# Two-layer encoder with neighbourhood attention, Hyena convolution and product-key experts

A Trainium2 kernel in raw Bass, and a series of changes to it. Each change is traced through the code, then its result is given.

For each of `DEPTH` layers the sync engine streams 328 weight tiles through a four-slot `ring`. The scalar engine copies each tile's high part into `w_hi`, gpsimd or the vector engine subtracts it to get `w_lo`, and the tensor engine builds every product with a weight tile from three matmuls over these parts. In the expert stage the vector engine sorts scores and forms routing slots while the tensor engine contracts `u_tile` after `u_tile` and the scalar engine writes their gelus into `experts`. One-hot products then give routing weights per group of four tokens, the vector engine multiplies them into `experts`, and `v_tile` sums the result. Counting semaphores order all of it; `Signal.at` offsets a wait by a fixed number of increments per layer.

## The inputs

The reference program's inputs, by name, type and shape:

~~~text
x: float32 [1, 256, 1024]
norm1_g: float32 [2, 1024]
w_in: float32 [2, 1024, 5120]
gate_b: float32 [2, 2, 1024]
na_q_g: float32 [2, 64]
na_k_g: float32 [2, 64]
na_rpb: float32 [2, 8, 15, 31]
hy_conv_w: float32 [2, 3, 1536]
hy_conv_b: float32 [2, 1536]
hy_w1: float32 [2, 33, 64]
hy_b1: float32 [2, 64]
hy_freq: float32 [2, 64]
hy_w2: float32 [2, 64, 64]
hy_b2: float32 [2, 64]
hy_w3: float32 [2, 64, 1024]
hy_bias: float32 [2, 512]
w_up_na: float32 [2, 512, 1024]
w_up_hy: float32 [2, 512, 1024]
w_out: float32 [2, 1024, 1024]
norm2_g: float32 [2, 1024]
peer_wq: float32 [2, 1024, 2048]
peer_subkeys: float32 [2, 8, 2, 128, 128]
peer_u: float32 [2, 16384, 1024]
peer_v: float32 [2, 16384, 1024]
~~~

## The kernel

This version passes the check below. Parts that the changes do not touch are left out, as marked.

~~~python
import math
from contextlib import ExitStack
import numpy as np
import concourse.bass as bass
from concourse import mybir
from concourse.alu_op_type import AluOpType as ALU
P = 128
D = 1024
S = 256
DEPTH = 2
GRID_W = 64
ROWS = S // GRID_W
NH = 8
HD = 64
KR_MAX = 8
KW = 16
HW = 512
BANDS = 16
POS = 1 + 2 * BANDS
FFN = 64
PH = 8
NK = 128
TOPK = 16
EPS = 1e-6
KT = D // P
TT = S // P
RING = 4
HT = D // 2
T_QK, T_V, T_HY, T_GATE = 0, 8, 12, 24
T_UP, T_OUT, T_WQ, T_U = 40, 48, 56, 72
T_VT = T_U + NK
TILES = T_VT + NK
GROUPS = TILES // RING
AHEAD = 2
SORTED = 52
ROUTED = 60
TOK = 4
TGROUPS = S // TOK
LATE = NK - ROUTED
C_G1, C_G2, C_GB, C_QG, C_KG, C_CW, C_CB = 0, 8, 16, 32, 33, 34, 70
N_COLS = 82
F32 = mybir.dt.float32
BF16 = mybir.dt.bfloat16
F32R = mybir.dt.float32r
U32 = mybir.dt.uint32
ACT = mybir.ActivationFunctionType
AX = mybir.AxisListType.X
POOL_TILES = T_VT
LOWEST = -3.0e38
MAGIC = 1.5 * 2.0 ** 23
TWO_PI_HI = 6.28125
TWO_PI_LO = 2.0 * math.pi - TWO_PI_HI
PI_BELOW = 3.1415925
class Signal:
    def __init__(self, sem, per_layer):
        self.sem, self.per_layer = sem, per_layer
    def at(self, layer, count):
        return layer * self.per_layer + count
def encoder_kernel(nc, x_in, stream, subkeys, cols, ffn_cols, w1_in, w2_in, w3_in, skip_in, rpb_in,
                   pos_in, dft_in, decay_in, spread_in, mask_in, mats_in, iota_in, out):
    ctx = ExitStack()
    with ctx:
        def sb(name, shape, dt=F32):
            return ctx.enter_context(nc.sbuf_tensor(name, shape, dt))
        def sem(name):
            return ctx.enter_context(nc.semaphore(name))
        def sig(name, per_layer):
            return Signal(sem(name), per_layer)
        arena = sb("arena", [P, NK * S])
        ring = sb("ring", [P, RING, D])
        xT = sb("xT", [P, KT, S])
        act_hi = sb("act_hi", [P, KT, S], F32R)
        act_lo = sb("act_lo", [P, KT, S], F32R)
        w_hi = sb("w_hi", [P, 2 * AHEAD, HT], F32R)
        w_lo = sb("w_lo", [P, 2 * AHEAD, HT], F32R)
        e_hi = sb("e_hi", [P, AHEAD, S], F32R)
        e_lo = sb("e_lo", [P, AHEAD, S], F32R)
        mats = sb("mats", [P, 3, P])
        iota = sb("iota", [P, P])
        iota_k = sb("iota_k", [P, TOPK])
        eps_col = sb("eps_col", [P, 1])
        iota_t = sb("iota_t", [P, NK, TOK], BF16)
        all_cols = sb("all_cols", [P, DEPTH, N_COLS])
        col = sb("col", [P, N_COLS])
        half_gate_b = sb("half_gate_b", [P, 16])
        norm_tmp = sb("norm_tmp", [P, 3, S])
        soft = sb("soft", [P, 2, 3, TT])
        slotT = sb("slotT", [P, 5, S], BF16)
        table_dummy = sb("table_dummy", [P, 1])
        w_rest = sb("w_rest", [P, P])
        onehot_i = sb("onehot_i", [P, 2, NK, TOK], BF16)
        onehot_j = sb("onehot_j", [P, NK, TOK], BF16)
        weighted_j = sb("weighted_j", [P, 2, 3, NK, TOK], BF16)
        bank = [ctx.enter_context(nc.psum_tensor(f"bank{i}", [P, 512], F32)) for i in range(8)]
# ... lines 95 to 219 left out
        expd_ready = sig("expd_ready", 1)
        slots_ready = sig("slots_ready", 1)
        slotT_done = sig("slotT_done", TT)
        route_done = sig("route_done", 1)
        onehot_ready = sig("onehot_ready", TGROUPS)
        g_done = sig("g_done", TGROUPS)
        g_used = sig("g_used", TGROUPS)
# ... lines 227 to 234 left out
        def _(sp):
            def load(n, slot):
                sp.dma_start(ring[:, slot, :], stream[bass.ds(n, 1), :, :].rearrange("a p n -> (a p) n")
                             ).then_inc(ring_full[slot].sem, 16)
            def refill(turn, slot):
                for half in range(2):
                    sp.wait_ge(lo_ready[half].sem, turn * RING + (slot + 1 - RING))
                load(turn * RING + slot, slot)
            def layer_loads(l):
                at = bass.ds(l, 1)
                def small(signal, dst, src):
                    sp.dma_start(dst, src).then_inc(signal.sem, 16)
                def offsets(r):
                    qt, p0 = r // 2, (r % 2) * GRID_W
                    small(tables_in, bias[p0:p0 + GRID_W, :, qt, :].rearrange("c h (k n) -> c h k n", k=ROWS),
                          rpb_in[at, :, :, ROWS - 1 - r:2 * ROWS - 1 - r, :].rearrange("a c h k n -> (a c) h k n"))
# ... lines 251 to 265 left out
                for r in range(ROWS):
                    refill(l * GROUPS + 2, r % RING)
                    offsets(r)
                with sp.Fori(l * GROUPS + 3, (l + 1) * GROUPS) as turn:
                    for slot in range(RING):
                        refill(turn, slot)
# ... lines 272 to 274 left out
            for slot in range(RING):
                load(slot, slot)
            with sp.Fori(0, DEPTH - 1) as l:
                layer_loads(l)
                for slot in range(RING):
# ... lines 280 to 284 left out
        def low_parts(eng, l, i, tile, halves=(0, 1)):
            for half in halves:
                eng.wait_ge(hi_ready.sem, hi_ready.at(l, i * (2 * RING) + (2 * tile + half + 1)))
                part_ = 2 * (tile % AHEAD) + half
                eng.tensor_tensor(w_lo[:, part_, :], ring[:, tile % RING, half * HT:(half + 1) * HT],
                                  w_hi[:, part_, :].bitcast(F32), ALU.subtract).then_inc(lo_ready[half].sem, 1)
        @block.gpsimd
        def _(pool):
            with pool.Fori(0, DEPTH) as l:
                with pool.Fori(0, POOL_TILES // RING) as i:
                    pool.wait_ge(layer_chain, l + 1)
                    for s in range(RING):
                        low_parts(pool, l, i, s)
                def expert_low(i, n):
                    pool.wait_ge(e_hi_ready.sem, e_hi_ready.at(l, i * RING + (n + 1)))
                    pool.tensor_tensor(e_lo[:, n % AHEAD, :], experts[:, bass.ds(i * RING + n, 1), :].rearrange(
                        "p a t -> p (a t)"), e_hi[:, n % AHEAD, :].bitcast(F32), ALU.subtract
                        ).then_inc(e_lo_ready.sem, 1)
# ... lines 303 to 305 left out
                def v_low(i, n):
                    expert_low(i, n + AHEAD)
                    low_parts(pool, l, i, T_VT + n + AHEAD, [1])
                with pool.Fori(0, NK // RING - 1) as i:
                    for s in range(RING):
                        v_low(i, s)
# ... lines 312 to 314 left out
        def _(act):
# ... lines 316 to 328 left out
            with act.Fori(0, DEPTH) as l:
                n_split = [0]
                def split_next():
                    n = n_split[0]
                    n_split[0] += 1
                    high_parts(l, 0, n)
                act.drain()
                act.sem_clear(act_chain)
                def link(ins):
                    steps[0] += 1
                    ins.then_inc(act_chain, 1)
                    act.wait_ge(act_chain, steps[0])
                def root(tmp, src, n, done):
                    nc.scalar.activation(tmp[0:n, 0, :], src, ACT.Sqrt, bias=eps_col[0:n, :]).then_inc(done, 1)
                def load_table(function):
                    nc.scalar.activation(table_dummy[:, :], eps_col[:, :], function)
                def tile_wait(tile):
                    assert n_split[0] == tile + AHEAD
                    split_next()
                def copy_tile(tile, m, dst):
                    tile_wait(tile)
                    nc.scalar.activation(dst, bank[m % 4][:, 0:S], ACT.Copy).then_inc(tile_copied.sem, 1)
                def square(n, b):
                    two = slice(2 * b, 2 * b + 2)
                    nc.scalar.activation(squares[:, two, :], xT[:, two, :], ACT.Square).then_inc(sq_ready.sem, 1)
                def norm_root(n):
                    load_table(ACT.Sqrt)
                    act.wait_ge(ms_done.sem, ms_done.at(l, n))
                    root(norm_tmp, bank[3][:, 0:S], P, root_ready.sem)
                def norm_high(n):
                    for b in range(KT // 2):
                        act.wait_ge(h_made.sem, h_made.at(l, (n - 1) * (KT // 2) + b + 1))
                        nc.scalar.activation(act_hi[:, 2 * b:2 * b + 2, :], hT[:, 2 * b:2 * b + 2, :], ACT.Copy
                                             ).then_inc(h_hi_ready.sem, 1)
# ... lines 363 to 375 left out
                def hyena_in(n):
                    copy_tile(T_HY + n, 8 + n, u_pad[:, n, 1:S + 1])
                def sine(n, dst):
                    act.wait_ge(arg_ready.sem, arg_ready.at(l, n))
                    nc.scalar.activation(dst[0:FFN, :], arg[0:FFN, :], ACT.Sin).then_inc(sin_done.sem, 1)
# ... lines 381 to 398 left out
                def gate(m):
                    tile_wait(T_GATE + m)
                    nc.scalar.activation(gates[:, m, :], bank[m % 4][:, 0:S], ACT.Tanh, scale=0.5,
                                         bias=half_gate_b[:, m:m + 1]).then_inc(tile_copied.sem, 1)
# ... lines 403 to 407 left out
                                                    accum_out=soft[:, h % 2, 1, qt:qt + 1])
                        if qt == 0:
                            link(last)
                    last.then_inc(exp_done.sem, 1)
                head_exp(0)
                head_exp(1)
                for h in range(NH):
                    gate(2 * h)
                    act.wait_ge(pT_done.sem, pT_done.at(l, h + 1))
                    nc.scalar.activation(probs_T[:, h % 2, :, :], bank[6][:, :].rearrange(
                        "p (k q) -> p k q", k=TT), ACT.Copy).then_inc(pT_ready.sem, 1)
                    gate(2 * h + 1)
                    if h + 2 < NH:
                        head_exp(h + 2)
                for tt in range(TT):
                    act.wait_ge(zt_done.sem, zt_done.at(l, tt + 1))
                    nc.scalar.activation(z_tok[:, tt, :], bank[4 + tt][:, :], ACT.Copy).then_inc(zt_ready.sem, 1)
                for n in range(T_UP, T_OUT):
                    tile_wait(n)
                for m in range(8):
                    if m < 7:
                        tile_wait(T_OUT + m)
                    if m % 2:
                        act.wait_ge(out_used.sem, out_used.at(l, m + 1))
                        square(2, m // 2)
                tile_wait(T_OUT + 7)
                act.dma_start(subk[:, :, :], subkeys[bass.ds(l, 1)].rearrange("a p m n -> (a p) m n")
                              ).then_inc(subk_in.sem, 16)
                norm_root(2)
                norm_high(2)
                with act.Fori(0, (T_U - T_WQ) // RING) as w:
                    for s in range(RING):
                        high_parts(l, w, T_WQ + s + AHEAD)
                        nc.scalar.activation(q2T[:, bass.ds(w * RING + s, 1), :].rearrange("p a t -> p (a t)"),
                                             bank[s % 4][:, 0:S], ACT.Copy).then_inc(tile_copied.sem, 1)
                for n in range(8):
                    tt, g = n // 4, n % 4
                    act.wait_ge(score_done.sem, score_done.at(l, n + 1))
                    nc.scalar.activation(s_all[:, tt, g * 512:(g + 1) * 512], bank[4 + g][:, :], ACT.Copy
                                         ).then_inc(score_copied.sem, 1)
                def gelus(first, count):
                    with act.Fori(0, count // RING) as i:
                        for s in range(RING):
                            high_parts(l, i, T_U + first + s + AHEAD)
                            nc.scalar.activation(experts[:, bass.ds(i * RING + (first + s), 1), :].rearrange(
                                "p a t -> p (a t)"), bank[s % 2][:, 0:S], ACT.Gelu_apprx_tanh
                                ).then_inc(gelu_done.sem, 1)
                def expert_high(i, n):
                    nc.scalar.activation(e_hi[:, n % AHEAD, :], experts[:, bass.ds(i * RING + n, 1), :].rearrange(
                        "p a t -> p (a t)"), ACT.Copy).then_inc(e_hi_ready.sem, 1)
                def late_gelu(i, n):
                    high_parts(l, i, T_U + ROUTED + n + AHEAD)
                    if n >= 2:
                        act.wait_ge(late_stored.sem, late_stored.at(l, i * RING + (n - 1)))
                    nc.scalar.activation(fresh[:, n % 2, :], bank[n % 2][:, 0:S], ACT.Gelu_apprx_tanh
                                         ).then_inc(gelu_done.sem, 1)
                load_table(ACT.Gelu_apprx_tanh)
                gelus(0, SORTED - RING)
                act.wait_ge(best_ready.sem, best_ready.at(l, 1))
                nc.scalar.activation(expd[:, :, :], expd[:, :, :], ACT.Exp).then_inc(expd_ready.sem, 1)
                load_table(ACT.Gelu_apprx_tanh)
                gelus(SORTED - RING, ROUTED - SORTED + RING)
                act.wait_ge(route_done.sem, route_done.at(l, 1))
                for n in range(RING):
                    late_gelu(0, n)
                with act.Fori(0, LATE // RING - 2) as i:
                    for s in range(RING):
                        late_gelu(i, RING + s)
                for n in range(LATE - RING, LATE):
                    if n == LATE - 1:
                        act.wait_ge(g_used.sem, g_used.at(l, TGROUPS))
                        expert_high(0, 0)
                    late_gelu(0, n)
                expert_high(0, 1)
                def v_parts(i, n):
                    act.wait_ge(tile_done.sem, tile_done.at(l, i * RING + (T_VT + n + 1)))
                    expert_high(i, n + AHEAD)
                    high_parts(l, i, T_VT + n + AHEAD)
                for n in range(RING):
                    if n == 1:
                        act.wait_ge(late_stored.sem, late_stored.at(l, LATE))
                    v_parts(0, n)
                with act.Fori(0, NK // RING - 2) as i:
                    for s in range(RING):
                        v_parts(i, RING + s)
                for n in range(NK - RING, NK - AHEAD):
                    v_parts(0, n)
        @block.vector
        def _(dve):
            count = [0]
            V = nc.vector
            V.memset(eps_col[:, :], EPS)
            for b in range(KT // 2):
                dve.wait_ge(x_loaded[b], 16)
                V.drain().then_inc(trunk_in.sem, 1)
            dve.wait_ge(consts_in, 32)
            V.tensor_copy(iota_k[:, :], iota[:, 0:TOPK])
            V.tensor_copy(iota_t[:, :, :], iota[:, :].unsqueeze(2).to_broadcast([P, NK, TOK]))
            V.drain().then_inc(layer_chain, 1)
            with dve.Fori(0, DEPTH) as l:
                dve.drain()
                dve.sem_clear(dve_chain)
                def link(ins):
                    count[0] += 1
                    ins.then_inc(dve_chain, 1)
                    dve.wait_ge(dve_chain, count[0])
                def refine(tmp, src, n):
                    y0, t, y = tmp[0:n, 1, :], tmp[0:n, 0, :], tmp[0:n, 2, :]
                    link(V.reciprocal(y0, tmp[0:n, 0, :]))
                    link(V.scalar_tensor_tensor(t, y0, -0.5, y0, ALU.mult, ALU.mult))
                    link(V.scalar_tensor_tensor(t, src, EPS, t, ALU.add, ALU.mult))
                    return V.scalar_tensor_tensor(y, t, 1.5, y0, ALU.add, ALU.mult)
                def norm(n, gain):
                    dve.wait_ge(root_ready.sem, root_ready.at(l, n))
                    link(refine(norm_tmp, bank[3][:, 0:S], P))
                    first = (n - 1) * (KT // 2)
                    for b in range(KT // 2 + 1):
                        if b < KT // 2:
                            for k in (2 * b, 2 * b + 1):
# ... lines 527 to 534 left out
                def two_parts(src, k, n):
                    link(V.tensor_copy(act_hi[:, k:k + n, :], src))
                    return V.tensor_tensor(act_lo[:, k:k + n, :], src, act_hi[:, k:k + n, :].bitcast(F32),
                                           ALU.subtract)
# ... lines 539 to 560 left out
                def normalise_qk(n):
                    dve.wait_ge(spread_done.sem, spread_done.at(l, n + 1))
                    gain = C_QG if n < 2 else C_KG
                    V.scalar_tensor_tensor(qk_n[:, 2 * n:2 * n + 2, :].rearrange("p a t -> p (a t)"),
                                           qk_raw[:, 2 * n:2 * n + 2, :].rearrange("p a t -> p (a t)"),
                                           col[:, gain:gain + 1], bank[4 + n % 2][:, :], ALU.mult, ALU.mult
                                           ).then_inc(qk_ready.sem, 1)
# ... lines 568 to 645 left out
                def gated_attention(m):
                    dve.wait_ge(tile_done.sem, tile_done.at(l, T_UP + m // 2 + 1))
                    V.scalar_tensor_tensor(merged[:, m, :], gates[:, m, :], 1.0, bank[m % 4][:, 0:S],
                                           ALU.add, ALU.mult).then_inc(up_used.sem, 1)
                def gated_hyena(m):
                    dve.wait_ge(tile_done.sem, tile_done.at(l, T_UP + 4 + m // 2 + 1))
                    link(V.scalar_tensor_tensor(prod[:, m % 2, 0:S], gates[:, 8 + m, :], 1.0, bank[m % 4][:, 0:S],
                                                ALU.add, ALU.mult))
                    V.tensor_tensor(merged[:, m, :], merged[:, m, :], prod[:, m % 2, 0:S], ALU.add
                                    ).then_inc(up_used.sem, 1)
                def merged_parts(k):
                    dve.wait_ge(up_used.sem, up_used.at(l, 8 + k + 2))
                    two_parts(merged[:, k:k + 2, :], k, 2).then_inc(merged_split.sem, 1)
# ... lines 659 to 687 left out
                taken = [0]
                with dve.Fori(0, TT) as tt:
                    dve.drain()
                    dve.sem_clear(route_chain)
                    def step(ins):
                        taken[0] += 1
                        ins.then_inc(route_chain, 1)
                        dve.wait_ge(route_chain, taken[0])
                    dve.wait_ge(score_copied.sem, tt * 4 + score_copied.at(l, 4))
                    step(V.tensor_copy(s_cur[:, :, :].rearrange("p a b -> p (a b)"),
                                       s_all[:, bass.ds(tt, 1), :].rearrange("p a b -> p (a b)")))
                    for m in range(2 * PH):
                        step(V.max(top_s[:, m, 0:8], s_cur[:, m, :]))
                        V.max_index(top_i[:, m, 0:8], top_s[:, m, 0:8], s_cur[:, m, :])
                        step(V.match_replace(s_rest[:, m, :], top_s[:, m, 0:8], s_cur[:, m, :], LOWEST))
                        step(V.max(top_s[:, m, 8:16], s_rest[:, m, :]))
                        V.max_index(top_i[:, m, 8:16], top_s[:, m, 8:16], s_rest[:, m, :])
                    sides = top_s[:, :, :].rearrange("p (h s) k -> p h s k", s=2)
                    wide = [P, PH, TOPK, TOPK]
                    step(V.tensor_tensor(cand[:, :, :, :], sides[:, :, 0, :].unsqueeze(3).to_broadcast(wide),
                                         sides[:, :, 1, :].unsqueeze(2).to_broadcast(wide), ALU.add))
                    for h in range(PH):
                        c = cand[:, h, :, :].rearrange("p a b -> p (a b)")
                        b0, b1 = best_s[:, h * TOPK:h * TOPK + 8], best_s[:, h * TOPK + 8:h * TOPK + 16]
                        step(V.max(b0, c))
                        V.max_index(best_i[:, h, 0:8], b0, c)
                        step(V.match_replace(cand_rest[:, h, :], b0, c, LOWEST))
                        step(V.max(b1, cand_rest[:, h, :]))
                        step(V.max_index(best_i[:, h, 8:16], b1, cand_rest[:, h, :]))
                    flat_i = best_i[:, :, :].rearrange("p h k -> p (h k)")
                    V.tensor_scalar(rank[:, 0, :], flat_i, 4, None, ALU.logical_shift_right)
                    step(V.tensor_scalar(rank[:, 1, :], flat_i, TOPK - 1, None, ALU.bitwise_and))
                    V.tensor_copy(rank_f[:, :, :], rank[:, :, :])
                    V.tensor_copy(best_all[:, bass.ds(tt, 1), :].rearrange("p a k -> p (a k)"), best_s[:, :])
                    step(V.tensor_copy(top_if[:, :, :, :].rearrange("p h s k -> p (h s) k"), top_i[:, :, :]))
                    for side in range(2):
                        shape3 = [P, PH * TOPK, TOPK]
                        step(V.tensor_tensor(pick[:, :, :], rank_f[:, side, :].unsqueeze(2).to_broadcast(shape3),
                                             iota_k[:, :].unsqueeze(1).to_broadcast(shape3), ALU.is_equal))
                        pick4 = pick[:, :, :].rearrange("p (h k) a -> p h k a", h=PH)
                        step(V.tensor_tensor(pick4, pick4,
                                             top_if[:, :, side, :].unsqueeze(2).to_broadcast(wide), ALU.mult))
                        step(V.tensor_reduce(slots[:, bass.ds(tt, 1), side, :].rearrange("p a k -> p (a k)"),
                                             pick[:, :, :], AX, ALU.add))
                best_v = best_all[:, :, :].rearrange("p t (h k) -> p (t h) k", k=TOPK)
                expd_v = expd[:, :, :].rearrange("p t (h k) -> p (t h) k", k=TOPK)
                shape = [P, TT * PH, TOPK]
                V.tensor_tensor(expd_v, best_v, best_v[:, :, 0:1].to_broadcast(shape), ALU.subtract
                                ).then_inc(best_ready.sem, 1)
                dve.wait_ge(expd_ready.sem, expd_ready.at(l, 1))
                den = top_if[:, :, :, :].rearrange("p a b c -> p (a b c)")
                link(V.tensor_reduce(den[:, 0:16], expd_v, AX, ALU.add))
                link(V.reciprocal(den[:, 16:32], den[:, 0:16]))
                for tt in range(TT):
                    ins = V.tensor_tensor(slots[:, tt, 2, :].rearrange("p (h k) -> p h k", k=TOPK),
                                          expd[:, tt, :].rearrange("p (h k) -> p h k", k=TOPK),
                                          den[:, 16 + 8 * tt:24 + 8 * tt].unsqueeze(2).to_broadcast([P, PH, TOPK]),
                                          ALU.mult)
                ins.then_inc(slots_ready.sem, 1)
                dve.wait_ge(slots_ready.sem, slots_ready.at(l, 1))
                link(V.memset(experts[:, ROUTED:NK, :], 1.0))
                for tt in range(TT):
                    dve.wait_ge(slotT_done.sem, slotT_done.at(l, tt + 1))
                    cols_ = slice(tt * P, (tt + 1) * P)
                    src = bank[2 + tt][:, 0:3 * P].rearrange("p (c t) -> p c t", c=3)
                    link(V.tensor_copy(slotT[:, 0:3, cols_], src))
                    link(V.tensor_tensor(w_rest[:, :], src[:, 2, :], slotT[:, 2, cols_], ALU.subtract))
                    link(V.tensor_copy(slotT[:, 3, cols_], w_rest[:, :]))
                    link(V.tensor_tensor(w_rest[:, :], w_rest[:, :], slotT[:, 3, cols_], ALU.subtract))
                    ins = V.tensor_copy(slotT[:, 4, cols_], w_rest[:, :])
                    if tt == 0:
                        link(ins)
                ins.then_inc(route_done.sem, 1)
                def one_hots(i, n):
                    tokens = bass.ds(i * (RING * TOK) + n * TOK, TOK)
                    def over_keys(c):
                        return slotT[:, c, tokens].unsqueeze(1).to_broadcast([P, NK, TOK])
                    if n:
                        dve.wait_ge(onehot_ready.sem, onehot_ready.at(l, i * RING + n))
                    V.tensor_tensor(onehot_j[:, :, :], iota_t[:, :, :], over_keys(1), ALU.is_equal
                                    ).then_inc(onehot_chain, 1)
                    V.tensor_tensor(onehot_i[:, n % 2, :, :], iota_t[:, :, :], over_keys(0), ALU.is_equal)
                    built[0] += 1
                    dve.wait_ge(onehot_chain, built[0])
                    V.tensor_tensor(weighted_j[:, n % 2, :, :, :],
                                    onehot_j[:, :, :].unsqueeze(1).to_broadcast([P, 3, NK, TOK]),
                                    slotT[:, 2:5, tokens].unsqueeze(2).to_broadcast([P, 3, NK, TOK]),
                                    ALU.mult).then_inc(onehot_ready.sem, 1)
                def weight_experts(i, n):
                    dve.wait_ge(g_done.sem, g_done.at(l, i * RING + (n + 1)))
                    if n:
                        dve.wait_ge(late_stored.sem, late_stored.at(l, i * RING + n))
                    tokens = bass.ds(i * (RING * TOK) + n * TOK, TOK)
                    w = experts[:, :, tokens]
                    V.tensor_tensor(w, w, bank[2 + n % 2][:, :].rearrange("p (t j) -> p j t", t=TOK),
                                    ALU.mult).then_inc(g_used.sem, 1)
                def store_late(i, n):
                    dve.wait_ge(gelu_done.sem, gelu_done.at(l, i * RING + (ROUTED + n + 1)))
                    w = experts[:, bass.ds(i * RING + (ROUTED + n), 1), :].rearrange("p a t -> p (a t)")
                    V.tensor_tensor(w, w, fresh[:, n % 2, :], ALU.mult).then_inc(late_stored.sem, 1)
                def token_group(i, n):
                    weight_experts(i, n)
                    if n + 2 < TGROUPS:
                        one_hots(i, n + 2)
                    dve.wait_ge(g_used.sem, g_used.at(l, i * RING + (n + 1)))
                    store_late(i, n)
                built = [0]
                dve.drain()
                dve.sem_clear(onehot_chain)
                one_hots(0, 0)
                one_hots(0, 1)
                dve.wait_ge(gelu_done.sem, gelu_done.at(l, ROUTED))
                for n in range(RING):
                    token_group(0, n)
                with dve.Fori(0, TGROUPS // RING - 2) as i:
                    dve.drain()
                    dve.sem_clear(onehot_chain)
                    built = [0]
                    for s in range(RING):
                        token_group(i, RING + s)
                dve.drain()
                dve.sem_clear(onehot_chain)
                built = [0]
                for n in range(TGROUPS - RING, TGROUPS):
                    token_group(0, n)
                for n in range(TGROUPS, LATE):
                    store_late(0, n)
                    if n == LATE - AHEAD:
                        dve.wait_ge(lo_ready[0].sem, lo_ready[0].at(l, POOL_TILES))
                    if n >= LATE - AHEAD:
                        low_parts(V, l, 0, POOL_TILES + n - (LATE - AHEAD), [0])
                with dve.Fori(0, NK // RING - 1) as i:
                    for s in range(RING):
                        low_parts(V, l, i, T_VT + s + AHEAD, [0])
                for n in range(TILES - RING + AHEAD, TILES):
                    low_parts(V, l, 0, n, [0])
# ... lines 824 to 830 left out
        def _(pe):
            T = nc.tensor
            with pe.Fori(0, DEPTH) as l:
                def parts_ready(i, tile, half):
                    pe.wait_ge(lo_ready[half].sem, lo_ready[half].at(l, i * RING + (tile + 1)))
                def weights(part_, tile, k):
                    return part_[:, 2 * (tile % AHEAD) + k // 4, (k % 4) * P:(k % 4 + 1) * P]
                def product(out_, tile, j, k, start, stop):
                    T.matmul(out_, weights(w_hi, tile, j), act_hi[:, k, :], start=start, stop=False,
                             skip_group_check=True)
                    T.matmul(out_, weights(w_hi, tile, j), act_lo[:, k, :], start=False, stop=False,
                             skip_group_check=True)
                    return T.matmul(out_, weights(w_lo, tile, j), act_hi[:, k, :], start=False, stop=stop,
                                    skip_group_check=True)
# ... lines 845 to 852 left out
                def trunk_part(n):
                    def wait(k):
                        if k % 2 == 0:
                            pe.wait_ge(h_ready.sem, h_ready.at(l, (n - 1) * (KT // 2) + k // 2 + 1))
                    return wait
                def project(tile, m, wait=None):
                    if m >= 4:
                        pe.wait_ge(tile_copied.sem, tile_copied.at(l, m - 3))
                    contract(bank[m % 4][:, 0:S], 0, tile, wait=wait).then_inc(tile_done.sem, 1)
                def mean_square(n, b):
                    pe.wait_ge(sq_ready.sem, sq_ready.at(l, (n - 1) * (KT // 2) + b + 1))
                    for k in (2 * b, 2 * b + 1):
                        ins = T.matmul(bank[3][:, 0:S], mean_all, squares[:, k, :], start=(k == 0),
                                       stop=(k == KT - 1), skip_group_check=True)
                    if b == KT // 2 - 1:
                        ins.then_inc(ms_done.sem, 1)
                def spread_scale(n):
                    for m in (2 * n, 2 * n + 1):
                        ins = T.matmul(bank[4 + n % 2][:, (m % 2) * S:(m % 2 + 1) * S], spread[0:2 * NH, m, :],
                                       qk_tmp[0:2 * NH, 2, :], start=True, stop=True)
                    ins.then_inc(spread_done.sem, 1)
# ... lines 874 to 1023 left out
                            ins = product(bank[4 + m][:, 0:S], T_OUT + m, k, k, k == 0, k == 7)
                        if k0:
                            ins.then_inc(tile_done.sem, 1)
                for m in range(2, 8):
                    if m >= 4:
                        pe.wait_ge(out_used.sem, out_used.at(l, m - 3))
                    contract(bank[4 + m % 4][:, 0:S], 0, T_OUT + m).then_inc(tile_done.sem, 1)
                    if m in (3, 5):
                        mean_square(2, m // 2 - 1)
                mean_square(2, 2)
                mean_square(2, 3)
                for s in range(RING):
                    contract(bank[s % 4][:, 0:S], 0, T_WQ + s, wait=trunk_part(2) if s == 0 else None
                             ).then_inc(tile_done.sem, 1)
                with pe.Fori(1, (T_U - T_WQ) // RING) as w:
                    for s in range(RING):
                        pe.wait_ge(tile_copied.sem, tile_copied.at(l, w * RING + (36 + s - 3)))
                        contract(bank[s % 4][:, 0:S], w, T_WQ + s).then_inc(tile_done.sem, 1)
                pe.wait_ge(subk_in.sem, subk_in.at(l, 16))
                for n in range(8):
                    tt, g = n // 4, n % 4
                    if n < 4:
                        pe.wait_ge(tile_copied.sem, tile_copied.at(l, 36 + 4 * (g + 1)))
                    else:
                        pe.wait_ge(score_copied.sem, score_copied.at(l, n - 3))
                    for c in range(4):
                        m = 4 * g + c
                        ins = T.matmul(bank[4 + g][:, c * P:(c + 1) * P], q2T[:, m, tt * P:(tt + 1) * P],
                                       subk[:, m, :], start=True, stop=True)
                    ins.then_inc(score_done.sem, 1)
                def u_tile(i, s, first):
                    if first + s >= 2:
                        pe.wait_ge(gelu_done.sem, gelu_done.at(l, i * RING + (first + s - 1)))
                    contract(bank[s % 2][:, 0:S], i, T_U + first + s).then_inc(tile_done.sem, 1)
                def routing_weights(i, n):
                    pe.wait_ge(onehot_ready.sem, onehot_ready.at(l, i * RING + (n + 1)))
                    for t in range(TOK):
                        for c in range(3):
                            ins = T.matmul(bank[2 + n % 2][:, t * NK:(t + 1) * NK], onehot_i[:, n % 2, :, t],
                                           weighted_j[:, n % 2, c, :, t], start=(c == 0), stop=(c == 2))
                    ins.then_inc(g_done.sem, 1)
                def v_tile(i, n):
                    first, last = i is None and n == 0, n == NK - 1
                    i = 0 if i is None else i
                    pe.wait_ge(e_lo_ready.sem, e_lo_ready.at(l, i * RING + (n + 1)))
                    tile = T_VT + n
                    for ct in range(KT):
                        if ct % 4 == 0:
                            parts_ready(i, tile, ct // 4)
                        for w_, e_ in ((w_hi, e_hi), (w_hi, e_lo), (w_lo, e_hi)):
                            opens = first and ct % 2 == 0 and w_ is w_hi and e_ is e_hi
                            ins = T.matmul(bank[4 + ct // 2][:, (ct % 2) * S:(ct % 2 + 1) * S], weights(w_, tile, ct),
                                           e_[:, n % AHEAD, :], start=opens, stop=last and w_ is w_lo,
                                           skip_group_check=True)
                    ins.then_inc(tile_done.sem, 1)
                for s in range(RING):
                    u_tile(0, s, 0)
                with pe.Fori(0, SORTED // RING - 1) as i:
                    for s in range(RING):
                        u_tile(i, s, RING)
                pe.wait_ge(slots_ready.sem, slots_ready.at(l, 1))
                for tt in range(TT):
                    for c in range(3):
                        ins = T.transpose(bank[2 + tt][:, c * P:(c + 1) * P], slots[:, tt, c, :], identity)
                    ins.then_inc(slotT_done.sem, 1)
                with pe.Fori(0, (ROUTED - SORTED) // RING) as i:
                    for s in range(RING):
                        u_tile(i, s, SORTED)
                with pe.Fori(0, TGROUPS // RING) as i:
                    for s in range(RING):
                        routing_weights(i, s)
                        u_tile(i, s, ROUTED)
                with pe.Fori(0, (LATE - TGROUPS) // RING) as i:
                    for s in range(RING):
                        u_tile(i, s, ROUTED + TGROUPS)
                pe.wait_ge(score_copied.sem, score_copied.at(l, 8))
                for n in range(RING):
                    v_tile(None, n)
                with pe.Fori(0, NK // RING - 2) as i:
                    for s in range(RING):
                        v_tile(i, RING + s)
                for n in range(NK - RING, NK):
                    v_tile(None, n)
def constants():
    f32 = np.float32
    t = np.linspace(0.0, 1.0, S, dtype=f32)[:, None]
    w = (2.0 * math.pi * np.arange(S, dtype=f32)[:, None] / S).astype(f32)
    f = np.linspace(1e-4, BANDS - 1, BANDS, dtype=f32)[None, :]
    pos = np.concatenate([t, np.cos(f * w), -np.sin(f * w)], axis=-1).astype(f32)
    lo, hi = math.log(1e-2) / 1.5, math.log(1e-2) / 0.3
    deltas = np.linspace(lo, hi, HW, dtype=f32)
    decay = np.exp(-t * np.abs(deltas)[None, :]).astype(f32)
    theta = np.outer(np.arange(S), np.arange(S) + 0.5) * (2.0 * math.pi / (2 * S))
    ahead = np.stack([np.cos(theta), -np.sin(theta)])
    back = np.stack([np.cos(theta.T), -np.sin(theta.T)]) / S
    dft = np.concatenate([ahead, back]).astype(f32).reshape(4, TT, P, S).transpose(2, 0, 1, 3)
    c = np.arange(GRID_W)
    c0 = np.clip(c - KW // 2, 0, GRID_W - KW)
    inside = (c[None, :] >= c0[:, None]) & (c[None, :] < c0[:, None] + KW)
    mask = np.tile(np.where(inside, 0.0, -1e30).astype(f32), (2, ROWS))
    heads = np.zeros((P, KT, 2 * NH))
    for m in range(KT):
        for half in range(2):
            heads[half * HD:(half + 1) * HD, m, 2 * m + half] = 1.0
    mats = np.stack([np.eye(P), np.full((P, P), 1.0 / D), heads.reshape(P, P) / HD], axis=1).astype(f32)
    iota = np.tile(np.arange(P, dtype=f32), (P, 1))
    return {
        "pos_in": np.ascontiguousarray(pos.T), "dft_in": np.ascontiguousarray(dft),
        "decay_in": np.ascontiguousarray(decay.reshape(TT, P, HW).transpose(1, 0, 2)),
        "spread_in": np.ascontiguousarray(heads.transpose(2, 1, 0)).astype(f32), "mask_in": mask, "mats_in": mats, "iota_in": iota,
    }
def by_tiles(w):
    k, m = w.shape
    return w.reshape(k // P, P, m // P, P).transpose(2, 1, 0, 3).reshape(m // P, P, k)
def layer_stream(l, w_in, w_up_na, w_up_hy, w_out, peer_wq, peer_u, peer_v):
    na, hy = NH * HD, HW
    v = w_in[l][:, 2 * na:3 * na].reshape(4, 2, P, na).transpose(0, 2, 1, 3).reshape(4, P, D)
    up = [by_tiles(w[l]).reshape(4, 2, P, HW).transpose(0, 2, 1, 3).reshape(4, P, D) for w in (w_up_na, w_up_hy)]
    ut = peer_u[l].reshape(NK, NK, KT, P).transpose(1, 3, 2, 0).reshape(NK, P, D)
    vt = peer_v[l].reshape(NK, NK, D).transpose(1, 0, 2)
    return [by_tiles(w_in[l][:, 0:2 * na]), v, by_tiles(w_in[l][:, 3 * na:3 * na + 3 * hy]),
            by_tiles(w_in[l][:, 3 * na + 3 * hy:]), *up, by_tiles(w_out[l]), by_tiles(peer_wq[l]),
            ut, vt]
def kernel(**inputs):
    import concourse.bacc as bacc
    from concourse.bass_utils import run_bass_kernel_spmd
    a = {k: np.asarray(v) for k, v in inputs.items()}
# ... lines 1151 to 1154 left out
    def column(v):
        return v.reshape(DEPTH, -1, P).transpose(0, 2, 1)
    gate_b = a["gate_b"].reshape(DEPTH, 2 * D)
    taps = a["hy_conv_w"].reshape(DEPTH, 3, 12, P).transpose(0, 3, 2, 1).reshape(DEPTH, P, 36)
    cols = np.concatenate([
        column(a["norm1_g"]), column(a["norm2_g"]), column(gate_b),
        np.tile(a["na_q_g"], (1, 2))[:, :, None], np.tile(a["na_k_g"], (1, 2))[:, :, None],
# ... lines 1162 to 1177 left out
    aps = {k: nc.dram_tensor(k, v.shape, mybir.dt.from_np(v.dtype), kind="ExternalInput").ap()
           for k, v in arrays.items()}
    out = nc.dram_tensor("out", (P, KT, S), F32, kind="ExternalOutput").ap()
# ... lines 1181 to 1185 left out
~~~

## The check

Each version is built for the chip and then run in the instruction-level simulator with its race detector on. The run must end, and the outputs must be finite and agree with the reference within bounds. A version can fail by a data race (a PSUM bank conflict among them), a semaphore race, a deadlock, NaN or inf, wrong values, a read of memory that it has not written, or a refusal by the build. The simulator fills memory that was never written with NaN and refuses most reads of bytes that still belong to an earlier tile.

## Change 1, to the kernel above

This one passes the check and is taken as given; a later change starts from it.

~~~diff
--- before.py
+++ after.py
@@ -32,8 +32,7 @@
 TILES = T_VT + NK
 GROUPS = TILES // RING
 AHEAD = 2
-SORTED = 52
-ROUTED = 60
+ROUTED = 56
 TOK = 4
 TGROUPS = S // TOK
 LATE = NK - ROUTED
@@ -462,11 +461,11 @@
                     nc.scalar.activation(fresh[:, n % 2, :], bank[n % 2][:, 0:S], ACT.Gelu_apprx_tanh
                                          ).then_inc(gelu_done.sem, 1)
                 load_table(ACT.Gelu_apprx_tanh)
-                gelus(0, SORTED - RING)
+                gelus(0, ROUTED - RING)
                 act.wait_ge(best_ready.sem, best_ready.at(l, 1))
                 nc.scalar.activation(expd[:, :, :], expd[:, :, :], ACT.Exp).then_inc(expd_ready.sem, 1)
                 load_table(ACT.Gelu_apprx_tanh)
-                gelus(SORTED - RING, ROUTED - SORTED + RING)
+                gelus(ROUTED - RING, RING)
                 act.wait_ge(route_done.sem, route_done.at(l, 1))
                 for n in range(RING):
                     late_gelu(0, n)
@@ -1078,7 +1077,7 @@
                     ins.then_inc(tile_done.sem, 1)
                 for s in range(RING):
                     u_tile(0, s, 0)
-                with pe.Fori(0, SORTED // RING - 1) as i:
+                with pe.Fori(0, ROUTED // RING - 1) as i:
                     for s in range(RING):
                         u_tile(i, s, RING)
                 pe.wait_ge(slots_ready.sem, slots_ready.at(l, 1))
@@ -1086,9 +1085,6 @@
                     for c in range(3):
                         ins = T.transpose(bank[2 + tt][:, c * P:(c + 1) * P], slots[:, tt, c, :], identity)
                     ins.then_inc(slotT_done.sem, 1)
-                with pe.Fori(0, (ROUTED - SORTED) // RING) as i:
-                    for s in range(RING):
-                        u_tile(i, s, SORTED)
                 with pe.Fori(0, TGROUPS // RING) as i:
                     for s in range(RING):
                         routing_weights(i, s)
~~~

## Change 2, to the kernel above

~~~diff
--- before.py
+++ after.py
@@ -462,7 +462,7 @@
                     nc.scalar.activation(fresh[:, n % 2, :], bank[n % 2][:, 0:S], ACT.Gelu_apprx_tanh
                                          ).then_inc(gelu_done.sem, 1)
                 load_table(ACT.Gelu_apprx_tanh)
-                gelus(0, SORTED - RING)
+                gelus(0, ROUTED - RING)
                 act.wait_ge(best_ready.sem, best_ready.at(l, 1))
                 nc.scalar.activation(expd[:, :, :], expd[:, :, :], ACT.Exp).then_inc(expd_ready.sem, 1)
                 load_table(ACT.Gelu_apprx_tanh)
@@ -1078,7 +1078,7 @@
                     ins.then_inc(tile_done.sem, 1)
                 for s in range(RING):
                     u_tile(0, s, 0)
-                with pe.Fori(0, SORTED // RING - 1) as i:
+                with pe.Fori(0, ROUTED // RING - 1) as i:
                     for s in range(RING):
                         u_tile(i, s, RING)
                 pe.wait_ge(slots_ready.sem, slots_ready.at(l, 1))
~~~

The first `gelus` call now covers `ROUTED - RING` tiles and the first `u_tile` loop runs to `ROUTED`, while the later `gelus` call and the loop from `SORTED` stay. Two things are to be checked: whether every `experts` tile below `ROUTED` is contracted and activated exactly once, and whether `tile_done` and `gelu_done` advance by the per-layer counts that their waits assume.

`gelus(0, ROUTED - RING)` activates tiles 0 to 55, counted from `T_U`, and the second `gelus` call starts at 48 and runs 12 tiles, 48 to 59. The changed `u_tile` loop takes 4 to 59, and the loop from `SORTED` takes 52 to 59. Eight tiles are activated twice and eight contracted twice.

With 68 late tiles, `gelu_done` advances by 56 + 12 + 68 = 136 and the `u_tile` share of `tile_done` also by 136, where the waits assume 128. Increment 57 of `gelu_done` is a second activation of tile 48.

Each gelu is preceded by `high_parts` two tiles ahead. The first call splits up to tile 57; the second begins again at tile 50, slot (72 + 50) % 4 = 2. Tile 54 is contracted by then, so its low parts exist, and `refill` needs no more to load tile 58 into slot 2. The scalar engine has asked for no tile past 57, so its read of `ring` is unordered with that DMA. The repeated contractions come later, since even tile 58 needs `gelu_done` at 57.

Verdict: it fails with a data race.

Result: the version failed with a data race.

~~~text
RaceCondition: Single-core race (core 0)
READ(ring) without proper synchronization with prior op WRITE(ring) that updates ring_full2 to 528, but this READ only waited on ring_full2 >= 512. The prior op is SDMA packets on HWDGE queue of SP (qSPDynamicHW) engines 0,1,2,3,4,5,6,7,8,9,10,11,12,13,14,15 (#148 on engine 0).
Prior Instruction I-141 :  SP DMACopy out=[dt.float32@ring_set+2048:[[4096, 128], [1, 1024]], R64[SP_bcreg0_lo:SP_bcreg0_hi]] in=[dt.float32@stream_set:R[SP_tmp_139][[1024, 128], [1, 1024]], R64[SP_bcreg0_lo:SP_bcreg0_hi]] queue=qSPDynamicHW mode=Copy oob_is_err=True cce_op=AluOpType.bypass single_packet=False ant_dge_precooked=True  update:S[ring_full2]+=16
[cut]
~~~

## Change 3, to the kernel above

~~~diff
--- before.py
+++ after.py
@@ -466,7 +466,7 @@
                 act.wait_ge(best_ready.sem, best_ready.at(l, 1))
                 nc.scalar.activation(expd[:, :, :], expd[:, :, :], ACT.Exp).then_inc(expd_ready.sem, 1)
                 load_table(ACT.Gelu_apprx_tanh)
-                gelus(SORTED - RING, ROUTED - SORTED + RING)
+                gelus(ROUTED - RING, RING)
                 act.wait_ge(route_done.sem, route_done.at(l, 1))
                 for n in range(RING):
                     late_gelu(0, n)
~~~

The second `gelus` call now starts at `ROUTED - RING` and covers `RING` tiles, while the first call still covers `SORTED - RING` tiles. Two things are to be checked: whether `gelu_done` reaches every count that `u_tile` and the vector engine wait for, and whether the two calls together run `high_parts` and write `experts` for every tile below `ROUTED`.

`gelus(0, SORTED - RING)` adds 48 to `gelu_done`, `gelus(ROUTED - RING, RING)` adds 4 and `late_gelu` 68, which makes 120 per layer. The last `store_late` waits for 128, and already `u_tile` for tile 50, counted from `T_U`, waits for 49, which only the second call can add.

The first call activates tiles 0 to 47 and, two ahead, splits up to tile 49. The second activates 56 to 59 and splits 58 to 61. Tiles 48 to 55 are never activated, and tiles 50 to 57 never split.

The second call opens with `high_parts` for stream tile 72 + 58 = 130, which lies in `ring` slot 2 once loaded. Stream tile 122 is the first unsplit one, so `hi_ready` stands at 244 while `low_parts` on gpsimd asks for 2 * 122 + 1 = 245. `lo_ready` thus stays at 122. `refill` for tile 126, ahead of the load of 130, asks for 124 + 3 - 4 = 123. The scalar engine waits for the sync engine, the sync engine for gpsimd, and gpsimd for the scalar engine.

Verdict: it deadlocks.

Result: the version deadlocked.

~~~text
DeadlockException: Deadlock detected!
simulate(): machine quiescent with 11 timeline(s) still parked — deadlock:
  Core 0: ACT waits for SP, SP waits for PL, PL waits for ACT.
  The program has branches, so an instruction said to be still to come may never run.
  Core 0: ACT is stuck at I-1237 (RegisterAlu, just before kernel.py:323): ring_full2 (Sem111) is 496 and must be >= 528. SP I-84 (DMACopy, kernel.py:237) adds 16 on each pass of its loop, and SP is stuck in that loop at I-134; 6 more instructions would add to it.
  Core 0: SP is stuck at I-134 (EventSemaphore, just before kernel.py:237): lo_ready0 (Sem114) is 122 and must be >= 123. PL I-282 (TensorTensor, kernel.py:289) adds 1 on each pass of its loop, and PL is stuck in that loop at I-306; 11 more instructions would add to it.
[cut]
~~~

## Change 4, on top of change 1

~~~diff
--- before.py
+++ after.py
@@ -32,7 +32,8 @@
 TILES = T_VT + NK
 GROUPS = TILES // RING
 AHEAD = 2
-ROUTED = 56
+SORTED = 52
+ROUTED = 60
 TOK = 4
 TGROUPS = S // TOK
 LATE = NK - ROUTED
@@ -743,7 +744,6 @@
                                           den[:, 16 + 8 * tt:24 + 8 * tt].unsqueeze(2).to_broadcast([P, PH, TOPK]),
                                           ALU.mult)
                 ins.then_inc(slots_ready.sem, 1)
-                dve.wait_ge(slots_ready.sem, slots_ready.at(l, 1))
                 link(V.memset(experts[:, ROUTED:NK, :], 1.0))
                 for tt in range(TT):
                     dve.wait_ge(slotT_done.sem, slotT_done.at(l, tt + 1))
@@ -761,8 +761,6 @@
                     tokens = bass.ds(i * (RING * TOK) + n * TOK, TOK)
                     def over_keys(c):
                         return slotT[:, c, tokens].unsqueeze(1).to_broadcast([P, NK, TOK])
-                    if n:
-                        dve.wait_ge(onehot_ready.sem, onehot_ready.at(l, i * RING + n))
                     V.tensor_tensor(onehot_j[:, :, :], iota_t[:, :, :], over_keys(1), ALU.is_equal
                                     ).then_inc(onehot_chain, 1)
                     V.tensor_tensor(onehot_i[:, n % 2, :, :], iota_t[:, :, :], over_keys(0), ALU.is_equal)
@@ -1085,6 +1083,9 @@
                     for c in range(3):
                         ins = T.transpose(bank[2 + tt][:, c * P:(c + 1) * P], slots[:, tt, c, :], identity)
                     ins.then_inc(slotT_done.sem, 1)
+                with pe.Fori(0, (ROUTED - SORTED) // RING) as i:
+                    for s in range(RING):
+                        u_tile(i, s, SORTED)
                 with pe.Fori(0, TGROUPS // RING) as i:
                     for s in range(RING):
                         routing_weights(i, s)
~~~

`SORTED` and `ROUTED` return to 52 and 60, the `u_tile` loop from `SORTED` is restored, and the vector engine's waits on `slots_ready` and `onehot_ready` are removed. Two things are to be checked: whether the memset of `experts` spares bytes of `expd` and `top_if` still being read, and whether the `u_tile` loops contract each tile below `ROUTED` exactly once.

`V.memset(experts[:, ROUTED:NK, :], 1.0)` now fills tiles 60 to 127 of `experts`, whose NK tiles of S floats are as large as `arena`. The two multiplies before it read `expd` and `den`, a view of `top_if`. In the version it starts from, the vector engine waited there for its own `slots_ready`. The wait on `slotT_done` behind the memset implies that count, so the memset was all it ordered: unless the wait was idle, the operands share its bytes. The newest wait is now the `link` on `V.reciprocal(den[:, 16:32], den[:, 0:16])`, ahead of both multiplies. The memset's write to `arena` is unordered with the `tt` = 0 multiply's read.

The first `u_tile` loop now has 60 // 4 - 1 = 14 trips, tiles 4 to 59, and the restored one has 2, tiles 52 to 59. Eight tiles are contracted twice, a second fault. That loop follows `slots_ready` and six transposes, and `one_hots`, with `onehot_j` unguarded, follows `slotT_done`. The memset waits for neither, so its race is met first.

Verdict: it fails with a data race.

Result: the version failed with a data race.

~~~text
RaceCondition: Single-core race (core 0)
WRITE(arena) without proper synchronization with prior op READ(arena) which is DVE instruction #493, but this WRITE is only synchronized with DVE instructions through #492.
Prior Instruction I-2429 : DVE TensorTensor wait:S[dve_chain]>=113 out=[dt.float32@norm_tmp_set+256:[[768, 128], [1, 128]]] in=[dt.float32@arena_set+32512:[[32768, 128], [1, 128]], dt.float32@arena_set+31248:[[32768, 128], [1, 8], [0, 16]]] op=AluOpType.mult 
Current Instruction I-2431 : DVE Memset out=[dt.float32@arena_set+15360:[[32768, 128], [1, 17408]]] mode=Const constant=1065353216  update:S[dve_chain]++1
~~~
